# A change to a kernel

A Trainium2 kernel in Tile for eight cores. Each change is traced through the code before it is run; then its result is given, and at the end why.

## The inputs

From the reference program:

~~~python
D_MODEL = 1024
BATCH = 1
SEQ = 1024
DEPTH = 1
GRID_W = 64
CTX_LEN = 256
D_MIX = D_MODEL
D_SSM = D_MIX // 2
SSM_HEADDIM = 64
SSM_HEADS = D_SSM // SSM_HEADDIM
SSM_STATE = 128
SSM_GROUPS = 2
SSM_CONV = 5
SSD_CHUNK = 128
XBC_DIM = D_SSM + 2 * SSM_GROUPS * SSM_STATE
D_CONV = D_MIX - D_SSM
CONV_WIDTH = 31
IN_COLS = D_SSM + XBC_DIM + 2 * SSM_HEADS + 2 * D_CONV
PEER_HEADS = 8
PEER_KEY_DIM = 256
N_KEYS = 128
N_EXPERTS = N_KEYS * N_KEYS
PEER_TOPK = 16
PEER_BLOCK = 128
EPS = 1e-6
kernel_name = "hymba_ssd_conformer_peer_dit_layer"
_first_inputs = setup_float32
~~~

The reference program's inputs, by name, type and shape, before any split over the cores:

~~~text
x: bfloat16 [1, 1024, 1024]
c: bfloat16 [1, 1024]
ctx: bfloat16 [1, 256, 1024]
c_ctx: bfloat16 [1024]
ada_w: bfloat16 [1, 1024, 6144]
ada_b: bfloat16 [1, 6144]
norm1_w: bfloat16 [1, 1024]
norm2_w: bfloat16 [1, 1024]
w_in: bfloat16 [1, 1024, 2576]
ssm_conv_w: bfloat16 [1, 5, 1024]
ssm_conv_b: bfloat16 [1, 1024]
ssm_dt_bias: bfloat16 [1, 2, 8]
ssm_a_log: bfloat16 [1, 2, 8]
ssm_d: bfloat16 [1, 8]
ssm_norm_w: bfloat16 [1, 512]
cfm_conv_w: bfloat16 [1, 31, 512]
cfm_conv_b: bfloat16 [1, 512]
cfm_ln_w: bfloat16 [1, 512]
cfm_ln_b: bfloat16 [1, 512]
w_out: bfloat16 [1, 1024, 1024]
peer_wq: bfloat16 [1, 1024, 2048]
peer_subkeys: bfloat16 [1, 8, 2, 128, 128]
peer_u: bfloat16 [1, 16384, 1024]
peer_v: bfloat16 [1, 16384, 1024]
final_norm_w: bfloat16 [1024]
~~~

## The kernel

This version passes the check below. Parts that the changes do not touch are left out, as marked.

~~~python
import numpy as np
import ml_dtypes
import concourse.bass as bass
import concourse.tile as tile
from concourse import mybir
BF = mybir.dt.bfloat16
F32 = mybir.dt.float32
I32 = mybir.dt.int32
AF = mybir.ActivationFunctionType
OP = mybir.AluOpType
AX = mybir.AxisListType
RG = [list(range(8))]
CAND = [16 // (a + 1) for a in range(8)]
NC = 50
def input_shard_spec():
    ax = ("core_a", "core_b", "hbm")
    return {
        "ada_w": (None, None, ax),
        "ada_b": (None, ax),
        "peer_u": (None, ax, None),
        "peer_v": (None, ax, None),
    }
def _tables():
    i = np.arange(128)
    b = np.zeros((128, 4, 128), np.float32)
# ... lines 26 to 47 left out
def kernel(tc, ins, outs):
    nc = tc.nc
    V, S, G, PE, SP = nc.vector, nc.scalar, nc.gpsimd, nc.tensor, nc.sync
    UNQ = nc.scalar
# ... lines 52 to 59 left out
    with es:
        C = es.enter_context(tc.sbuf_pool(name="const", bufs=1))
        PS = es.enter_context(tc.psum_pool(name="ps", bufs=1))
        P = es.enter_context(tc.sbuf_pool(name="persist", bufs=1))
        def bank(shape, dtype=F32, name="bank", tag="b"):
            return PS.tile(shape, dtype, name=name, tag=tag, bufs=4 if tag == "b" else 2)
        def mm(o, l, r, start, stop):
            PE.matmul(o, l, r, start=start, stop=stop)
        segs, cur = {}, [None, 0]
        def seg(name):
            ins_ = nc.cur_bb.bb.instructions
            if cur[0] is not None:
                segs.setdefault(cur[0], []).extend(ins_[cur[1]:])
            cur[0], cur[1] = name, len(ins_)
        def order(eng, *names, ready=False):
            et = eng.engine
            skip = () if ready else tc._collective_ready_signals
            ls = [[i for i in segs[n] if i.engine == et and i.name not in skip] for n in names]
            ls = [x for x in ls if x]
            for a, b in zip(ls, ls[1:]):
                for i in b:
                    for k in a:
                        tc.add_manual_dep(i, k.name, mybir.DependencyInfo(mybir.DependencyClass.NoSync, mybir.DependencyReason.DATA),
                                          reason="order")
        uid = [0]
        def rsqrt(s0, s1, r, eps):
            uid[0] += 1
            u = uid[0]
            v, y, t = (W.tile([128, 1], F32, name=f"r{c}{u}", tag=f"r{c}1") for c in "vyt")
            V.tensor_scalar(v[r], s0, s1, eps, OP.add, OP.add)
            V.tensor_scalar(y[r].bitcast(I32), v[r].bitcast(I32), -0.5, float(0x5F3759DF), OP.mult, OP.add)
            for _ in range(2):
                V.tensor_tensor(t[r], y[r], y[r], OP.mult)
                V.scalar_tensor_tensor(t[r], t[r], -0.5, v[r], OP.mult, OP.mult)
                V.scalar_tensor_tensor(y[r], t[r], 1.5, y[r], OP.add, OP.mult)
            return y
        cb = C.tile([128, 4, 128], BF, name="cb")
        ci = C.tile([128, 180], I32, name="ci")
        cc = C.tile([128, 16], F32, name="cc")
        ident, iota_b, mskF, mskB = cb[:, 0, :], cb[:, 1, :], cb[:, 2, :], cb[:, 3, :]
        xt = P.tile([128, 1024], BF, name="xt")
        skT = P.tile([128, 16, 128], BF, name="skT")
        xo = P.tile([128, 1024], F32, name="xo")
        g2b = P.tile([128, 1024], BF, name="g2b")
        fwb = P.tile([128, 1024], BF, name="fwb")
        h2T = P.tile([128, 8, 128], BF, name="h2T")
        uvb = P.tile([128, 16384], BF, name="uvb")
        big = P.tile([128, 24576], BF, name="big")
        t16 = P.tile([128, 8192], BF, name="t16")
# ... lines 109 to 119 left out
        M = mx.enter_context(tc.sbuf_pool(name="mixer", bufs=1))
        W = mx.enter_context(tc.sbuf_pool(name="work", bufs=2))
        xw = M.tile([128, 2, 512], BF, name="xw")
        xd = M.tile([128, 2, 512], BF, name="xd")
        ST = M.tile([128, 2, 8, 128], BF, name="ST")
        sc0 = M.tile([128, 128], BF, name="sc0")
        sN = M.tile([128, 128], BF, name="sN")
        sA = M.tile([128, 128], BF, name="sA")
        sB = M.tile([128, 128], BF, name="sB")
        sC = M.tile([17, 256], BF, name="sC")
        sH = M.tile([31, 256], BF, name="sH")
        sD = M.tile([16, 128], BF, name="sD")
        V.memset(sD[:], 0.0)
        xh = W.tile([4, 1024], BF, name="xh", tag="xn", bufs=2)
        rowb = xo[:].bitcast(BF)[0:1, 0:1728]
        srow = M.tile([1, 40], BF, name="srow")
        w_out = M.tile([128, 8, 1024], BF, name="w_out")
# ... lines 137 to 166 left out
        smT = C.tile([128, 50], F32, name="smT")
        ctT = C.tile([128, 22], F32, name="ctT")
        pt = bank([128, 1024], BF)
        PE.transpose(pt[:, 0:22], sc0[0:22, :], cb[0:22, 0, 0:22])
        V.tensor_copy(ctT[:], pt[:, 0:22])
        th = W.tile([128, 16], F32, name="th_c")
        sc2 = C.tile([128, 2, 8], BF, name="sc2")
# ... lines 174 to 180 left out
        hp.__enter__()
        modm = C.tile([128, 6, 2], F32, name="modm")
        moda = C.tile([128, 8, 12], F32, name="moda")
        V.scalar_tensor_tensor(modm[:], pa[:, 0:12].rearrange("p (i c) -> p i c", c=2), 0.5,
                               ctT[:, 16:22].unsqueeze(2).to_broadcast([128, 6, 2]), OP.mult, OP.add)
        hp.__exit__(None, None, None)
        V.tensor_copy(w_x[0:1, 2:6:2, 0], modm[0:1, 0])
        SP.dma_start(w_x[:, 2:4], wv[:, 2:4, 512:1552])
        SP.dma_start(w_x[:, 4:8], wv[:, 4:8, 512:1552])
        def prs(o, ss, eps, V=V):
            p, n = o.shape
            v = W.tile([128, 2], F32, name="pv_", bufs=3)
            V.tensor_scalar(v[0:p, 0:n], ss, eps, None, OP.add)
            quake(o, v[0:p, 0:n], V)
        def quake(o, v, V=V):
            p, n = o.shape
            t = W.tile([128, 2], F32, name="pt_", bufs=3)[0:p, 0:n]
            V.tensor_scalar(o.bitcast(I32), v.bitcast(I32), -0.5, float(0x5F3759DF), OP.mult, OP.add)
            for _ in range(2):
                V.tensor_tensor(t, o, o, OP.mult)
                if V is G:
                    V.tensor_tensor(t, t, v, OP.mult)
                    V.tensor_scalar(t, t, -0.5, 1.5, OP.mult, OP.add)
                    V.tensor_tensor(o, t, o, OP.mult)
                    continue
                V.scalar_tensor_tensor(t, t, -0.5, v, OP.mult, OP.mult)
                V.scalar_tensor_tensor(o, t, 1.5, o, OP.add, OP.mult)
        ssx = C.tile([128, 8], F32, name="ssx")
        rsx = C.tile([128, 8], F32, name="rsx")
        xn = W.tile([128, 1024], BF, name="xn", tag="xn", bufs=2)
        junk = W.tile([128, 1024], BF, name="junk", bufs=1)
        S.activation(junk[:], xt[:], AF.Square, accum_out=ssx[:, 0:1])
        prs(rsx[:, 0:1], ssx[:, 0:1], 1024e-6)
        V.tensor_scalar(xn[:], xt[:], rsx[:, 0:1], 32.0, OP.mult, OP.mult)
        pxs = [bank([128, 4, 128], BF, name="px") for _ in range(2)]
        for k in range(8):
            PE.transpose(pxs[k // 4][:, k % 4, :], xn[:, k * 128:(k + 1) * 128], ident)
        junk = W.tile([128, 1024], BF, name="junk", bufs=1)
        S.activation(junk[0:4], xh[:], AF.Square, accum_out=ssx[0:4, 1:2])
        prs(rsx[0:4, 1:2], ssx[0:4, 1:2], 1024e-6)
        xnh = W.tile([4, 1024], BF, name="xnh", tag="xn", bufs=2)
        V.tensor_scalar(xnh[:], xh[:], rsx[0:4, 1:2], 32.0, OP.mult, OP.mult)
        ph = bank([128, 8, 4], BF, name="ph")
        for k in range(8):
            PE.transpose(ph[:, k, :], xnh[:, k * 128:(k + 1) * 128], cb[0:4, 0, 0:4])
        for q in range(2):
            junk = W.tile([128, 1024], BF, name="junk", bufs=1)
            S.activation(junk[:], ctx[q], AF.Square, accum_out=ssx[:, 2 + q:3 + q])
        prs(rsx[:, 2:4], ssx[:, 2:4], 1024e-6, G)
        with tc.collective(replica_groups=RG, shared_outs=[moda[:]], sems=1) as c1:
            n1 = c1.remote_dma_broadcast_einops(moda[:], modm[:].rearrange("p i c -> p (i c)"),
                                                remote_sem=c1.sems[0], repeat="R p f -> S p R f")
            c1.wait_inc(c1.sems[0], n1, acquire=[moda[:]])
        mod = moda[:].rearrange("p r (i c) -> p (r i) c", c=2)
        pt = bank([128, 1024], BF)
        PE.transpose(pt[:, 0:8], sN[0:8, :], cb[0:8, 0, 0:8])
        n1T = C.tile([128, 8], F32, name="n1T")
        V.tensor_copy(n1T[:], pt[:, 0:8])
        cvT = C.tile([128, 112], F32, name="cvT")
        pt = bank([128, 1024], BF, tag="v")
        PE.transpose(pt[:, 0:40], sB[0:40, :], cb[0:40, 0, 0:40])
        V.tensor_scalar(cvT[:, 0:40], pt[:, 0:40], 0.5, None, OP.mult)
        for j in range(8):
            for k in range(5):
                w1 = cvT[:, k * 8 + j:k * 8 + j + 1]
                if k % 3 == 1:
                    S.activation(dgx[:, j, k], ident, AF.Copy, scale=w1)
                else:
                    V.tensor_scalar(dgx[:, j, k], ident, w1, None, OP.mult)
        pt = bank([128, 1024], BF, tag="u")
        for j in range(2):
            PE.transpose(pt[:, j * 32:j * 32 + 31], sH[:, j * 128:(j + 1) * 128], cb[0:31, 0, 0:31])
        V.tensor_scalar(cvT[:, 40:102].rearrange("p (j k) -> p j k", j=2), pt[:, 0:64].rearrange("p (j k) -> p j k", j=2)[:, :, 0:31], 0.5, None, OP.mult)
        pt = bank([128, 1024], BF, tag="u")
        PE.transpose(pt[:, 0:10], sD[0:10, :], cb[0:10, 0, 0:10])
        V.tensor_scalar(cvT[:, 102:112], pt[:, 0:10], 0.5, None, OP.mult)
        dgc = M.tile([128, 2, 5, 128], BF, name="dgc")
        vvT = C.tile([128, 34], F32, name="vvT")
        pt = bank([128, 1024], BF, tag="u")
        for j in range(2):
            PE.transpose(pt[:, j * 32:j * 32 + 17], sC[:, j * 128:(j + 1) * 128], cb[0:17, 0, 0:17])
        V.tensor_scalar(vvT[:].rearrange("p (j k) -> p j k", j=2), pt[:, 0:64].rearrange("p (j k) -> p j k", j=2)[:, :, 0:17], 0.5, None, OP.mult)
        hlf2 = C.tile([1, 128], BF, name="hlf2")
        one1 = C.tile([35, 128], BF, name="one1")
        hlf1 = C.tile([1, 128], BF, name="hlf1")
        V.memset(hlf1[:], 0.5)
        V.memset(one1[:], 1.0)
        cf = C.tile([128, 5, 128], F32, name="cf")
        triF, triB, sGT, sLT, ones32 = (cf[:, q, :] for q in range(5))
        neg = C.tile([128, 2, 128], BF, name="neg")
# ... lines 271 to 277 left out
        zp = M.tile([128, 2, 18, 64], BF, name="uva")
        V.memset(zp[:, :, 0], 0.0)
        V.memset(zp[:, :, 17], 0.0)
        uph = M.tile([128, 2, 2, 94], BF, name="uph")
        V.memset(uph[:], 0.0)
        xcT = M.tile([128, 2, 260], BF, name="xcT")
# ... lines 284 to 287 left out
        abc = C.tile([128, 16], F32, name="abc")
        dbc = C.tile([128, 8], F32, name="dbc")
# ... lines 290 to 292 left out
        ws1 = C.tile([128, 2, 8], F32, name="ws1")
# ... lines 294 to 303 left out
        uns = [W.tile([128, 1024], BF, name="un", bufs=3) for _ in range(3)]
        for un in uns:
# ... lines 306 to 316 left out
        SP.dma_start(ci[:], d_i[:])
        def diags(dst, src, lo, hi, n):
            for o in range(lo, hi, n):
                m = min(n, hi - o)
                G.tensor_tensor(dst[:, o:o + m], ident.unsqueeze(1).to_broadcast([128, m, 128]),
                                src[:, o:o + m].unsqueeze(2).to_broadcast([128, m, 128]), OP.mult)
# ... lines 323 to 329 left out
        hT = M.tile([128, 8, 132], BF, name="hT")
        seg('hT')
        for k in range(8):
            if k < 4:
                V.tensor_scalar(hT[:, k, 2:130], pxs[0][:, k], ws1[:, 0, k:k + 1], mod[:, k, 0:1], OP.mult, OP.add)
            else:
                S.activation(hT[:, k, 2:130], pxs[1][:, k - 4], AF.Identity, bias=mod[:, k, 0:1], scale=ws1[:, 0, k:k + 1])
        hh = W.tile([128, 8, 4], F32, name="hh", bufs=1)
# ... lines 338 to 346 left out
        for q in range(2):
# ... lines 348 to 350 left out
            xc = W.tile([128, 1024], BF, name="xc", tag="xn", bufs=2)
# ... lines 352 to 354 left out
            for k in range(8):
                PE.transpose(pc[:, k, :], xc[:, k * 128:(k + 1) * 128], ident)
            seg(None)
            pcx.append(pc)
# ... lines 359 to 362 left out
        g1b = M.tile([128, 1024], BF, name="g1b")
        modf = C.tile([128, 16], BF, name="modf")
        V.tensor_copy(modf[:, 0:8], mod[:, 16:24, 0])
        V.tensor_copy(modf[:, 8:16], mod[:, 40:48, 0])
        seg("g1b")
        for w, dst in ((0, g1b),):
            for q in range(2):
                p = bank([128, 512], name="pgb2", tag="u")
# ... lines 371 to 377 left out
        def softplus(o, ps, n):
            ab_ = W.tile([128, 32], F32, name="spa")
            u = W.tile([128, 32], F32, name="spu")
            y = W.tile([128, 32], F32, name="spy")
            e = W.tile([128, 32], F32, name="spe")
            f = W.tile([128, 32], F32, name="spf")
# ... lines 384 to 400 left out
        xbT = M.tile([128, 8, 132], BF, name="xbT")
        for j0 in (0, 3, 6):
# ... lines 403 to 411 left out
            o = xbT[:, j0:j0 + n, :].rearrange("p a b -> p (a b)")
            (S.copy if j0 == 3 else V.tensor_copy)(o, pb[:, 0:n * 132])
            if j0 == 0:
                dt = C.tile([128, 16], F32, name="dt")
                ac = C.tile([128, 16], F32, name="ac")
# ... lines 417 to 422 left out
                acum = C.tile([128, 32], F32, name="acum")
                nac = C.tile([128, 16], F32, name="nac")
                V.tensor_copy(acum[:], pk[:, 0:32])
                V.tensor_scalar(nac[:], acum[:, 0:16], -1.0, None, OP.mult)
                stm = M.tile([128, 8, 132], BF, name="stm")
                ets = C.tile([128, 16], F32, name="ets")
                eac = C.tile([128, 16], F32, name="eac")
                wst = C.tile([128, 16], F32, name="wst")
                t3 = W.tile([128, 16], F32, name="t3", bufs=1)
# ... lines 432 to 436 left out
        def silu2(o, ps, n, tag="th512"):
            t = W.tile([128, 384 if tag == "thc" else 512], F32, name="ths", tag=tag, bufs=1 if tag == "thc" else 2)
            S.activation(t[:, 0:n], ps, AF.Tanh)
            V.scalar_tensor_tensor(o, t[:, 0:n], 1.0, ps, OP.add, OP.mult)
        def conv_t(src, j0, nj, t0, o):
            p = bank([128, 512], name="pcv")
            mm(p[:, 0:nj * 128], hlf1[:], rowb[:, j0 * 128:(j0 + nj) * 128], True, False)
            for j in range(nj):
                for k in range(5):
                    mm(p[:, j * 128:(j + 1) * 128], src[:, j0 + j, t0 + k:t0 + k + 128], dgx[:, j0 + j, k], False, j == nj - 1 and k == 4)
            silu2(o, p[:, 0:nj * 128], nj * 128)
        xs = M.tile([128, 512], BF, name="xs")
        Bn = M.tile([128, 256], BF, name="Bn")
        BCT = M.tile([128, 4, 128], BF, name="BCT")
        conv_t(xbT, 4, 2, 0, Bn[:])
        conv_t(xbT, 0, 4, 0, xs[:])
        def hb(ap):
            return ap.unsqueeze(2).to_broadcast([128, 8, 64])
        v3 = lambda ap: ap.rearrange("p (h c) -> p h c", c=64)
        V.tensor_copy(stm[:, :, 128:132].bitcast(F32), ets[:].rearrange("p (d h) -> p h d", d=2))
        for d in range(2):
            V.tensor_tensor(v3(xw[:, d]), v3(xs[:]), hb(wst[:, d * 8:d * 8 + 8]), OP.mult)
            p = bank([128, 512], name="pst")
            for g in range(2):
                mm(p[:, g * 256:(g + 1) * 256], Bn[:, g * 128:(g + 1) * 128], xw[:, d, g * 256:(g + 1) * 256], True, True)
            (V.tensor_copy if d == 1 else S.copy)(stm[:, :, d * 64:(d + 1) * 64], p[:].rearrange("p (h c) -> p h c", c=64))
        hp.__exit__(None, None, None)
        wo = ins["w_out"][0].rearrange("(k p) c -> p k c", p=128)
        seg("wol")
        V.tensor_copy(w_out[0:1, 0:8:4, 0], stm[0:1, 0, 0:2])
        SP.dma_start(w_out[:, 0:4], wo[:, 0:4])
        SP.dma_start(w_out[:, 4:8], wo[:, 4:8])
        seg(None)
        sk = M.tile([128, 16, 128], BF, name="sk")
        rcv = M.tile([128, 8, 132], BF, name="rcv")
# ... lines 472 to 481 left out
        for i in range(3):
# ... lines 483 to 488 left out
            seg(None)
        pt = bank([128, 1024], BF, tag="u")
        PE.transpose(pt[:, 0:20], sA[0:20, :], cb[0:20, 0, 0:20])
        V.tensor_copy(smT[:, 0:8], pt[:, 0:8])
        lnh = C.tile([128, 12], F32, name="lnh")
        V.tensor_scalar(lnh[:], pt[:, 8:20], 0.5, None, OP.mult)
        catT = M.tile([128, 8, 128], BF, name="catT")
        hp = tc.high_priority(offset=3000)
        hp.__enter__()
        for q in range(2):
            for k in range(8):
                o = hcT[:, k, q * 128:(q + 1) * 128]
                if q == 0:
                    V.tensor_scalar(o, pcx[q][:, k], ws1[:, 1, k:k + 1], mod[:, k, 1:2], OP.mult, OP.add)
                else:
                    S.activation(o, pcx[q][:, k], AF.Identity, bias=mod[:, k, 1:2], scale=ws1[:, 1, k:k + 1])
        pd = bank([128, 512], name="pdc", tag="v")
# ... lines 506 to 510 left out
        dtc = C.tile([128, 2, 16], F32, name="dtc")
        acc = C.tile([128, 2, 16], F32, name="acc")
# ... lines 513 to 521 left out
        wsc = C.tile([128, 4, 8], F32, name="wsc")
        wc = C.tile([128, 4], F32, name="wc")
# ... lines 524 to 531 left out
        hp.__enter__()
        seg('ctx2')
        pxc = bank([128, 2, 256], name="pxc")
        for j, m in ((0, 128), (1, 64)):
            for k in range(8):
                mm(pxc[0:m, j], w_c[:, k, j * 128:j * 128 + m], hcT[:, k], k == 0, k == 7)
            (V.tensor_copy if j == 0 else S.copy)(xcT[0:m, j, 2:258], pxc[0:m, j])
        p = bank([128, 512], name="pcvc")
        for q in range(2):
# ... lines 541 to 546 left out
        xbc = M.tile([128, 2, 192], BF, name="xbc")
# ... lines 548 to 550 left out
        xwc = M.tile([128, 2, 2, 64], BF, name="xwc")
# ... lines 552 to 554 left out
        snd = M.tile([128, 8, 2, 64], BF, name="snd")
# ... lines 556 to 570 left out
        thg = W.tile([128, 512], F32, name="thg", tag="thg", bufs=1)
        um = M.tile([128, 2, 128], BF, name="um")
        seg('um')
        S.activation(thg[:], pgb[:], AF.Tanh, scale=0.5)
        V.scalar_tensor_tensor(um[:].rearrange("p a t -> p (a t)"), thg[:, 256:512], 1.0, pga[:, 256:512], OP.add, OP.mult)
        seg(None)
        seg("c2")
        with tc.collective(replica_groups=RG, shared_outs=[zp[:]], sems=1, stream="c2") as c2:
            n2 = c2.remote_dma_broadcast_einops(zp[:, :, 1:17, :].rearrange("p k r c -> p k (r c)"), um[:],
                                                remote_sem=c2.sems[0], repeat="R p k t -> S p k (R t)")
            c2.wait_inc(c2.sems[0], n2, acquire=[zp[:]])
        seg(None)
        hp.__exit__(None, None, None)
# ... lines 584 to 591 left out
        hp.__enter__()
        seg('rec')
        et = rcv[:, :, 128:132].bitcast(F32)
        for n in range(7):
# ... lines 596 to 601 left out
        sin = M.tile([128, 8, 2, 64], BF, name="sin")
# ... lines 603 to 613 left out
        UT = [k3(u) for u in UTs]
        id2 = M.tile([128, 128], BF, name="id2")
        def put(e, un, eng, ident=ident):
            p = bank([128, 8, 128], BF, name="put", tag="u")
            for k in range(8):
                PE.transpose(p[:, k], un[:, k * 128:(k + 1) * 128], ident)
            (S.copy if eng == 0 else V.tensor_copy)(UT[e], p[:])
        def un_load(q, un, e):
            q.dma_start(un, ins["peer_u"][0, e * 128:(e + 1) * 128, :])
        seg("xd")
        for d in range(2):
            V.tensor_tensor(v3(xd[:, d]), v3(xs[:]), hb(dt[:, d * 8:d * 8 + 8]), OP.mult)
        y0 = fwb[:].bitcast(F32)
        V.tensor_tensor(v3(y0), v3(xs[:]), hb(dbc[:]), OP.mult)
        seg(None)
        for k in range(8):
            seg("fold0" if k < 1 else "fold")
            for q in range(2):
                G.tensor_tensor(w_out[:, k, q * 512:(q + 1) * 512], w_out[:, k, q * 512:(q + 1) * 512], g1b[:, q * 512:(q + 1) * 512], OP.mult)
        seg(None)
        hp = tc.high_priority(offset=2000)
        hp.__enter__()
        seg('prb')
        for d in range(2):
            for q in range(2):
                p = bank([128, 4, 128], name="prb")
                mm(p[:], one1[32:35], rw[:, q * 4:q * 4 + 4, d * 128:(d + 1) * 128], True, False)
                mm(p[:], ident, neg[:, d].unsqueeze(1).to_broadcast([128, 4, 128]), False, True)
                for h in range(4):
                    c = d * 8 + q * 4 + h
                    S.activation(ST[:, d, q * 4 + h], p[:, h], AF.Exp, bias=nac[:, c:c + 1])
        V.memset(hlf2[:], 0.5)
        seg(None)
        seg('pz')
        pz = bank([128, 512], name="pz")
        for k in range(8):
            mm(pz[:], hT[:, k, 2:130], w_z[:, k], k == 0, k == 7)
        thz = W.tile([128, 512], F32, name="thz", tag="th512")
        zs = M.tile([128, 512], BF, name="zs")
        S.activation(thz[:], pz[:], AF.Tanh, scale=0.5)
        V.scalar_tensor_tensor(zs[:], thz[:], 1.0, pz[:], OP.add, OP.mult)
        seg(None)
        seg('pbct')
        p = bank([128, 512], name="pbct")
        for j in range(4):
            o = p[:, j * 128:(j + 1) * 128]
# ... lines 660 to 663 left out
        seg(None)
        seg('pbc')
        pbc = bank([128, 512], name="pbc")
        for g in range(2):
            mm(pbc[:, g * 128:(g + 1) * 128], BCT[:, g], BCT[:, 2 + g], True, True)
        BC = M.tile([128, 2, 128], BF, name="BC")
        S.copy(BC[:].rearrange("p g l -> p (g l)"), pbc[:, 0:256])
        for d in range(2):
            for q in range(2):
                V.tensor_tensor(ST[:, d, q * 4:q * 4 + 4], ST[:, d, q * 4:q * 4 + 4], BC[:, q].unsqueeze(1).to_broadcast([128, 4, 128]), OP.mult)
        seg(None)
        seg('pyd')
        ez = M.tile([128, 2, 512], BF, name="ez")
        for d in range(2):
            V.tensor_tensor(v3(ez[:, d]), v3(zs[:]), hb(eac[:, d * 8:d * 8 + 8]), OP.mult)
        pyd = bank([128, 512], name="pyd")
        for h in range(8):
            for d in range(2):
                mm(pyd[:, h * 64:(h + 1) * 64], ST[:, d, h], xd[:, d, h * 64:(h + 1) * 64], d == 0, d == 1)
        V.tensor_tensor(y0, y0, pyd[:], OP.add)
        V.tensor_tensor(y0, y0, zs[:], OP.mult)
        seg(None)
        hp.__exit__(None, None, None)
        lu = [big[:, 16384 + i * 1024:17408 + i * 1024] for i in range(8)]
        seg("lds")
        lv = big[:, 16384:24576].rearrange("p (e d) -> p e d", e=8)
# ... lines 690 to 699 left out
        with tc.high_priority(offset=4000):
            seg('poff')
            for d in range(2):
                po = bank([128, 512], name="poff")
                for g in range(2):
                    mm(po[:, g * 256:(g + 1) * 256], BCT[:, 2 + g], sin[:, g * 4:g * 4 + 4, d], g == 0, g == 1)
                yt = W.tile([128, 512], F32, name="yt", tag="th512")
                V.tensor_tensor(yt[:], po[:], ez[:, d], OP.mult)
                V.tensor_tensor(y0, y0, yt[:], OP.add)
            seg(None)
            seg('gn')
            gy = y0
            ssg = C.tile([128, 2], F32, name="ssg")
            rg = C.tile([128, 2], F32, name="rg")
            for g in range(2):
                junk = W.tile([128, 1024], BF, name="junk", bufs=1)
                S.activation(junk[:, 0:256], gy[:, g * 256:(g + 1) * 256], AF.Square, accum_out=ssg[:, g:g + 1])
            prs(rg[:], ssg[:], 1024e-6)
            gn = h2T[:].rearrange("p k t -> p (k t)")[:, 512:1024]
            for g in range(2):
                V.tensor_scalar(gn[:, g * 256:(g + 1) * 256], gy[:, g * 256:(g + 1) * 256], rg[:, g:g + 1], 32.0, OP.mult, OP.mult)
            seg(None)
            seg('pgt')
            pgt = bank([128, 4, 128], BF, name="pgt")
            for j in range(4):
                PE.transpose(pgt[:, j], gn[:, j * 128:(j + 1) * 128], ident)
            V.tensor_tensor(catT[:, 0:4], pgt[:], lnh[:, 8:12].unsqueeze(2).to_broadcast([128, 4, 128]), OP.mult)
            seg(None)
        pcf = bank([128, 512], name="pcf", tag="v")
        pch = bank([128, 2, 2, 64], name="pch", tag="v")
        for j in range(2):
            seg("pch%d" % j)
            for k in range(31):
                mm(pch[:, j], dgh[:, j * 31 + k], uph[:, j, :, k:k + 64], k == 0, k == 30)
        seg(None)
        seg('pcf')
        mm(pcf[:], one1[0:1], rowb[:, 1024:1536], True, False)
        cvh = M.tile([128, 256], BF, name="cvh")
        V.tensor_copy(cvh[:], pch[:].rearrange("p a b c -> p (a b c)"))
        for j in range(2):
            mm(pcf[:, j * 128:(j + 1) * 128], cvh[:, j * 128:(j + 1) * 128], ident, False, False)
        for j in range(2):
            for k in range(17):
                mm(pcf[:, 256 + j * 128:384 + j * 128], zp[:, j, k:k + 2, :], dgv[:, j * 17 + k], False, j == 1 and k == 16)
        seg(None)
        seg('ln')
        st = W.tile([128, 6], F32, name="bnst")
        mv = W.tile([128, 2], F32, name="mv")
        rl = W.tile([128, 1], F32, name="rl")
        seg("bn")
        V.bn_stats(st[:], pcf[:])
        seg("ln")
        V.bn_aggr(mv[:], st[:])
        prs(rl[:], mv[:, 1:2], 1e-6)
        ln = h2T[:].rearrange("p k t -> p (k t)")[:, 0:512]
        V.tensor_scalar(ln, pcf[:], mv[:, 0:1], rl[:, 0:1], OP.subtract, OP.mult)
        seg(None)
        seg('plt')
        plt = bank([128, 4, 128], BF, name="plt", tag="v")
        for j in range(4):
            PE.transpose(plt[:, j], ln[:, j * 128:(j + 1) * 128], ident)
        seg(None)
        seg('lt')
        lt = W.tile([128, 4, 128], F32, name="lt", tag="th512")
        ltt = W.tile([128, 4, 128], F32, name="ltt", tag="th512")
        for j in range(4):
            V.tensor_scalar(lt[:, j], plt[:, j], lnh[:, j:j + 1], lnh[:, 4 + j:5 + j], OP.mult, OP.add)
        S.activation(ltt[:], lt[:], AF.Tanh)
        V.scalar_tensor_tensor(catT[:, 4:8].rearrange("p a b -> p (a b)"), ltt[:].rearrange("p a b -> p (a b)"), 1.0,
                               lt[:].rearrange("p a b -> p (a b)"), OP.add, OP.mult)
        seg(None)
        ws2 = C.tile([128, 8], F32, name="ws2")
        V.scalar_tensor_tensor(ws2[:], mod[:, 32:40, 0], 1.0, smT[:, 0:8], OP.add, OP.mult)
        V.tensor_scalar(ws2[:], ws2[:], 32.0, None, OP.mult)
        with tc.high_priority(offset=-2000):
            seg("put0")
            for e in range(3):
                put(e, uns[e], 0)
            seg(None)
        with tc.high_priority(offset=-1000):
            for i, e in enumerate((3, 4, 5, 11, 12, 13, 14, 15)):
                seg("put1" if i < 2 else "pt%d" % e)
                put(e, lu[i], 0 if i < 2 else i % 2)
            seg(None)
        seg("ring")
        ring = [W.tile([128, 1024], BF, name="un", bufs=3) for _ in range(3)]
        for i in range(3):
            un_load(SP, ring[i][:], 6 + i)
        seg(None)
        pops = []
        for q in range(2):
            seg("pops%d" % q)
            p = bank([128, 512], name="pop")
            sl = slice(q * 512, (q + 1) * 512)
            mm(p[:], ident, xt[:, sl], True, False)
            for k in (0, 1, 2, 3):
                mm(p[:], catT[:, k], w_out[:, k, sl], False, False)
            pops.append(p)
        seg(None)
        with tc.high_priority(offset=4000):
            ss2 = C.tile([128, 4], F32, name="ss2")
            seg('popc')
            for q in range(2):
                p = pops[q]
                sl = slice(q * 512, (q + 1) * 512)
                for k in (4, 5, 6, 7):
                    mm(p[:], catT[:, k], w_out[:, k, sl], False, k == 7)
                junk = W.tile([128, 1024], BF, name="junk", bufs=1)
                S.activation(junk[:, 0:512], p[:], AF.Square, accum_out=ss2[:, q:q + 1])
            seg(None)
            seg('n2')
            V.tensor_scalar(ss2[:, 2:3], ss2[:, 0:1], ss2[:, 1:2], 1024e-6, OP.add, OP.add)
            quake(ss2[:, 3:4], ss2[:, 2:3])
            xn2 = W.tile([128, 1024], BF, name="xn2", tag="xn", bufs=2)
            V.tensor_scalar(xn2[:, 0:512], pops[0][:], ss2[:, 3:4], None, OP.mult)
            S.activation(xn2[:, 512:1024], pops[1][:], AF.Copy, scale=ss2[:, 3:4])
            ph2 = [bank([128, 4, 128], BF, name="ph2", tag="v") for _ in range(2)]
            for k in range(8):
                PE.transpose(ph2[k // 4][:, k % 4, :], xn2[:, k * 128:(k + 1) * 128], ident)
            for k in range(8):
                if k < 4:
                    V.tensor_scalar(h2T[:, k], ph2[0][:, k], ws2[:, k:k + 1], mod[:, 24 + k, 0:1], OP.mult, OP.add)
                else:
                    S.activation(h2T[:, k], ph2[1][:, k - 4], AF.Identity, bias=mod[:, 24 + k, 0:1], scale=ws2[:, k:k + 1])
            for q in range(2):
                V.tensor_copy(xo[:, q * 512:(q + 1) * 512], pops[q][:])
            seg(None)
# ... lines 827 to 835 left out
        with tc.high_priority(offset=0):
            for q in range(2):
                seg("psk%d" % q)
                p = bank([128, 8, 128], BF, name="psk", tag="u")
                for k in range(8):
                    PE.transpose(p[:, k], sk[:, q * 8 + k], id2[:])
                S.copy(skT[:, q * 8:(q + 1) * 8], p[:])
                seg(None)
        with tc.high_priority(offset=0):
            for i in range(3):
                seg("pt%d" % (6 + i))
                put(6 + i, ring[i], i % 2, id2[:])
                seg(None)
        for e in (9, 10):
            un = W.tile([128, 1024], BF, name="un", bufs=3)
            un_load(SP, un[:], e)
            seg("pt%d" % e)
            put(e, un, e % 2, id2[:])
            seg(None)
        mx.close()
        R = es.enter_context(tc.sbuf_pool(name="peer", bufs=1, reuse_waits="tile"))
        W = es.enter_context(tc.sbuf_pool(name="work2", bufs=2, reuse_waits="tile"))
        qT = R.tile([128, 16, 128], BF, name="qT", tag="qi")
        for m in range(4):
            p = bank([128, 4, 128], name="pq")
            for i in range(4):
                seg("q%d" % (m * 4 + i))
                for k in range(8):
                    c0 = (m * 4 + i) * 128
                    mm(p[:, i], wq[:, k, c0:c0 + 128], h2T[:, k], k == 0, k == 7)
            seg(None)
            (V.tensor_copy if m % 2 == 0 else S.copy)(qT[:, m * 4:m * 4 + 4], p[:])
        order(V, "hT", "xc")
        order(PE, "pxb0", "pc", "pxb3")
        order(V, "dgv", "rec")
        order(V, "xd", "um", "rec", "pz", "pbct", "pbc", "pyd", "poff", "bn", "gn", "n2")
        order(PE, "ctx2", "phc")
        order(PE, "ctx2", "prb", "pz", "pbct", "pch0", "pbc", "pch1", "pyd", "poff", "pcf", "put0", "pgt", "pops0", "plt", "pops1", "popc", "put1", "n2")
        order(S, "ctx2", "um", "prb")
        order(S, "wsc", "prb")
        order(S, "gn", "put0", "lt", "popc", "put1", "n2")
        order(SP, "rw", "wol", "lv", "sk", "wq", "ring")
        order(G, "fold0", "c2", "c4", "fold")
        order(G, "c4", "c5", ready=True)
        fill = ["pt%d" % e for e in (5, 11, 12, 13, 14, 15)] + ["psk0", "psk1"] + ["pt%d" % e for e in (6, 7, 8, 9, 10)]
        seq = ["n2"]
        for i in range(16):
            seq += ["q%d" % i] + fill[i:i + 1]
        order(PE, *seq)
        order(S, "n2", "pt5")
        order(V, "n2", "pt11")
        sv = R.tile([128, 16, 16], F32, name="sv")
        for m in range(4):
            p = bank([128, 4, 128], name="psc")
            for i in range(4):
                mm(p[:, i], qT[:, m * 4 + i], skT[:, m * 4 + i], True, True)
            pk_ = W.tile([128, 4, 128], I32, name="spk", bufs=1)
            V.scalar_tensor_tensor(pk_[:], p[:].bitcast(I32), -128, ci[:, 0:128].unsqueeze(1).to_broadcast([128, 4, 128]),
                                   OP.bitwise_and, OP.bitwise_or)
            for i in range(4):
                x = pk_[:, i].bitcast(F32)
                a = m * 4 + i
                tm = W.tile([128, 128], F32, name="tm", bufs=4)
                V.max(sv[:, a, 0:8], x)
                V.match_replace(tm[:], sv[:, a, 0:8], x, -3.0e38)
                V.max(sv[:, a, 8:16], tm[:])
        ii = R.tile([128, 256], I32, name="ii")
        i12 = R.tile([128, 8, 2, 16], BF, name="i12")
        V.tensor_scalar(ii[:], sv[:].rearrange("p a b -> p (a b)").bitcast(I32), 127, None, OP.bitwise_and)
        V.tensor_copy(i12[:].rearrange("p a b c -> p (a b c)"), ii[:])
        cand = R.tile([128, 8, NC], F32, name="cand")
# ... lines 907 to 913 left out
        cp = R.tile([128, 8, NC], I32, name="cp")
        V.scalar_tensor_tensor(cp[:], cand[:].bitcast(I32), -256, ci[:, 128:128 + NC].unsqueeze(1).to_broadcast([128, 8, NC]),
                               OP.bitwise_and, OP.bitwise_or)
        best = R.tile([128, 8, 16], F32, name="best")
        for h in range(8):
            x = cp[:, h].bitcast(F32)
            tm = W.tile([128, NC], F32, name="tm2", bufs=4)
# ... lines 921 to 923 left out
        gt = R.tile([128, 8, 16], F32, name="gt")
        gs = R.tile([128, 8], F32, name="gs")
# ... lines 926 to 929 left out
        trp = R.tile([128, 3, 128], BF, name="trp")
        V.tensor_tensor(trp[:, 2].rearrange("p (h k) -> p h k", h=8), gt[:], gs[:].unsqueeze(2).to_broadcast([128, 8, 16]), OP.mult)
        ab = R.tile([128, 2, 128], I32, name="ab")
        abf = R.tile([128, 2, 128], BF, name="abf")
# ... lines 934 to 940 left out
        iot = R.tile([128, 128, 16], BF, name="iot", tag="qi")
# ... lines 942 to 953 left out
        for q in range(3):
            PE.transpose(ptr[:, q], trp[:, q], ident)
        trT = R.tile([128, 3, 128], BF, name="trT")
        V.tensor_copy(trT[:], ptr[:])
        Gr = []
        for j in range(4):
# ... lines 960 to 973 left out
            gr = R.tile([128, 8, 512], BF, name=f"gr{j}")
# ... lines 975 to 979 left out
        A = R.tile([128, 16, 8, 128], BF, name="A")
        UO = (0, 1, 2, 3, 4, 5, 11, 12, 13, 14, 15, 6, 7, 8, 9, 10)
# ... lines 982 to 986 left out
                S.activation(A[:, e, hf * 4:hf * 4 + 4, :], p[:].rearrange("p (r t) -> p r t", r=4), AF.Gelu)
        G.tensor_tensor(g2b[:].rearrange("p (k c) -> p k c", c=128), ident.unsqueeze(1).to_broadcast([128, 8, 128]),
                        modf[:, 8:16].unsqueeze(2).to_broadcast([128, 8, 128]), OP.mult)
        Vt = []
        for e in UO:
            SP.dma_start(UTs[e], ins["peer_v"][0, e * 128:(e + 1) * 128, :])
        Vt = UTs
        SP.dma_start(fwb[:], ins["final_norm_w"][:].partition_broadcast(128))
        G.tensor_scalar(fwb[:], fwb[:], 32.0, None, OP.mult)
        fin = late[:, 8192:16384].rearrange("p (r d) -> p r d", r=8)
        yo = xo
        yf = late[:, 0:2048].bitcast(F32)
        so = R.tile([128, 1024], BF, name="so")
        ssf = R.tile([128, 2], F32, name="ssf")
        mh = R.tile([128, 1], F32, name="mh")
        G.memset(mh[:], -0.5)
        ov = out[0].rearrange("(r j t) d -> j t r d", j=4, t=32)
        def thalf(j, rj, q):
            r = slice(32 * j, 32 * j + 32)
            sl = slice(q * 512, (q + 1) * 512)
            x = rj[:, :, q * 128:(q + 1) * 128]
            seg(f"ts{j}{q}")
            for n in (4, 2):
                V.tensor_tensor(x[:, 0:n], x[:, 0:n], x[:, n:2 * n], OP.add)
            seg(None)
        def tmul(j, rj, q):
            r = slice(32 * j, 32 * j + 32)
            sl = slice(q * 512, (q + 1) * 512)
            x = rj[:, :, q * 128:(q + 1) * 128]
            seg(f"tp{j}{q}")
            p = bank([128, 512], name="pfin")
            for d in range(4):
                for s in range(2):
                    PE.matmul(p[r, d * 128:(d + 1) * 128], x[:, s, d * 32:(d + 1) * 32], g2b[:, (4 * q + d) * 128:(4 * q + d + 1) * 128],
                              start=s == 0, stop=s == 1, tile_position=(0, 32 * j))
            seg(f"tm{j}{q}")
            V.tensor_tensor(yo[r, sl], p[r], xo[r, sl], OP.add)
            S.activation(so[r, sl], yo[r, sl], AF.Square, accum_out=ssf[r, q:q + 1])
            V.tensor_tensor(yf[r, sl], yo[r, sl], fwb[r, sl], OP.mult)
            if q == 0:
                V.tensor_scalar(ssf[r, 0:1], ssf[r, 0:1], 1024e-6, None, OP.add)
            seg(None)
        def tend(j):
            r = slice(32 * j, 32 * j + 32)
            seg(f"te{j}")
            G.tensor_scalar(ssf[r, 1:2], ssf[r, 1:2], ssf[r, 0:1], None, OP.add)
            G.tensor_tensor(ssf[r, 1:2], ssf[r, 1:2], mh[r], OP.pow)
            V.tensor_scalar(so[r], yf[r], ssf[r, 1:2], None, OP.mult)
            seg(f"ag{j}")
            with tc.collective(replica_groups=RG, shared_outs=[fin[r]], sems=1, stream="ag") as cj:
                nj = cj.remote_dma_broadcast_einops(fin[r], so[r], remote_sem=cj.sems[0], repeat="R p f -> S p R f")
                cj.wait_inc(cj.sems[0], nj, acquire=[fin[r]])
            seg(None)
            SP.dma_start(ov[j], fin[r])
        def a2a(j, h, lo, hi):
            sj = e4[j % 2].rearrange("p (r f) -> p r f", r=8)[:, :, lo:hi]
            rj = e4[2 + j % 2].rearrange("p (r f) -> p r f", r=8)[:, :, lo:hi]
            seg(f"a2a{j}{h}")
            with tc.collective(replica_groups=RG, shared_outs=[rj], sems=1, stream=f"a2a{h}") as cj:
                nj = cj.remote_dma_broadcast_einops(rj, sj, remote_sem=cj.sems[0], rearrange="R p S f -> S p R f")
                cj.wait_inc(cj.sems[0], nj, acquire=[rj])
            seg(None)
        RJ = [e4[2 + j % 2].rearrange("p (r f) -> p r f", r=8) for j in range(4)]
        for j in range(4):
# ... lines 1051 to 1056 left out
            for d in range(0, 8, 2):
# ... lines 1058 to 1070 left out
                seg(f"ev{j}{d}")
                (S.copy if d % 4 == 0 or j == 3 and d == 6 else V.tensor_copy)(sj[:, :, d:d + 2, :].rearrange("p r d t -> p d r t"), p[:])
                seg(None)
                if j == 3 and d == 2:
                    a2a(3, 0, 0, 128)
            if j < 3:
                a2a(j, 0, 0, 256)
            else:
                a2a(3, 1, 128, 256)
        tmul(3, RJ[3], 0)
# ... lines 1081 to 1083 left out
        for j in range(1, 4):
            order(PE, f"v{j}4", f"tp{j - 1}0", f"tp{j - 1}1", f"v{j}6")
            order(V, f"ev{j}2", f"ts{j - 1}0", f"ts{j - 1}1", f"tm{j - 1}0", f"tm{j - 1}1", *(["ts30"] if j == 3 else []), f"te{j - 1}", *([f"ev{j}6"] if j < 3 else []))
            order(G, f"ag{j - 1}", f"a2a{j}{j // 3}")
        order(PE, "v36", "tp30")
        order(S, "tm20", "tm21", "ev36")
        order(V, "te2", "tm30", "ts31", "tm31")
~~~

## The check

Each version is built for the chip and then run in the instruction-level simulator with its race detector on. The run must end, and the outputs must be finite and agree with the reference within bounds. A version can fail by a data race, a semaphore race, a deadlock, NaN or inf, wrong values, a read of memory that it has not written, or a refusal by the build. The simulator fills memory that was never written with NaN and refuses most reads of bytes that still belong to an earlier tile. Tile gives a tile its slot at its first write; tiles of one tag take their slots in the order in which the code first writes them, while other ready work may be reordered; a deadlock over slots is found when the kernel is built.

## Change 1, to the kernel above

~~~diff
--- before.py
+++ after.py
@@ -192,6 +192,13 @@
             v = W.tile([128, 2], F32, name="pv_", bufs=3)
             V.tensor_scalar(v[0:p, 0:n], ss, eps, None, OP.add)
             quake(o, v[0:p, 0:n], V)
+        mh = C.tile([128, 2], F32, name="mh")
+        G.memset(mh[:], -0.5)
+        def grs(o, ss, eps):
+            p, n = o.shape
+            v = W.tile([128, 2], F32, name="pv_", bufs=3)
+            G.tensor_scalar(v[0:p, 0:n], ss, eps, None, OP.add)
+            G.tensor_tensor(o, v[0:p, 0:n], mh[0:p, 0:n], OP.pow)
         def quake(o, v, V=V):
             p, n = o.shape
             t = W.tile([128, 2], F32, name="pt_", bufs=3)[0:p, 0:n]
@@ -627,9 +634,10 @@
         V.tensor_tensor(v3(y0), v3(xs[:]), hb(dbc[:]), OP.mult)
         seg(None)
         for k in range(8):
-            seg("fold0" if k < 1 else "fold")
             for q in range(2):
-                G.tensor_tensor(w_out[:, k, q * 512:(q + 1) * 512], w_out[:, k, q * 512:(q + 1) * 512], g1b[:, q * 512:(q + 1) * 512], OP.mult)
+                i = k * 2 + q
+                seg(("fold0" if i < 2 else "fold") if i < 4 else "vf%d" % ((i >= 7) + (i >= 12)))
+                (G if i < 4 else V).tensor_tensor(w_out[:, k, q * 512:(q + 1) * 512], w_out[:, k, q * 512:(q + 1) * 512], g1b[:, q * 512:(q + 1) * 512], OP.mult)
         seg(None)
         hp = tc.high_priority(offset=2000)
         hp.__enter__()
@@ -714,7 +722,7 @@
             for g in range(2):
                 junk = W.tile([128, 1024], BF, name="junk", bufs=1)
                 S.activation(junk[:, 0:256], gy[:, g * 256:(g + 1) * 256], AF.Square, accum_out=ssg[:, g:g + 1])
-            prs(rg[:], ssg[:], 1024e-6)
+            grs(rg[:], ssg[:], 1024e-6)
             gn = h2T[:].rearrange("p k t -> p (k t)")[:, 512:1024]
             for g in range(2):
                 V.tensor_scalar(gn[:, g * 256:(g + 1) * 256], gy[:, g * 256:(g + 1) * 256], rg[:, g:g + 1], 32.0, OP.mult, OP.mult)
@@ -750,7 +758,7 @@
         V.bn_stats(st[:], pcf[:])
         seg("ln")
         V.bn_aggr(mv[:], st[:])
-        prs(rl[:], mv[:, 1:2], 1e-6)
+        grs(rl[:], mv[:, 1:2], 1e-6)
         ln = h2T[:].rearrange("p k t -> p (k t)")[:, 0:512]
         V.tensor_scalar(ln, pcf[:], mv[:, 0:1], rl[:, 0:1], OP.subtract, OP.mult)
         seg(None)
@@ -779,7 +787,7 @@
         with tc.high_priority(offset=-1000):
             for i, e in enumerate((3, 4, 5, 11, 12, 13, 14, 15)):
                 seg("put1" if i < 2 else "pt%d" % e)
-                put(e, lu[i], 0 if i < 2 else i % 2)
+                put(e, lu[i], int(e == 14))
             seg(None)
         seg("ring")
         ring = [W.tile([128, 1024], BF, name="un", bufs=3) for _ in range(3)]
@@ -809,7 +817,7 @@
             seg(None)
             seg('n2')
             V.tensor_scalar(ss2[:, 2:3], ss2[:, 0:1], ss2[:, 1:2], 1024e-6, OP.add, OP.add)
-            quake(ss2[:, 3:4], ss2[:, 2:3])
+            G.tensor_tensor(ss2[:, 3:4], ss2[:, 2:3], mh[:, 0:1], OP.pow)
             xn2 = W.tile([128, 1024], BF, name="xn2", tag="xn", bufs=2)
             V.tensor_scalar(xn2[:, 0:512], pops[0][:], ss2[:, 3:4], None, OP.mult)
             S.activation(xn2[:, 512:1024], pops[1][:], AF.Copy, scale=ss2[:, 3:4])
@@ -868,22 +876,22 @@
         order(V, "hT", "xc")
         order(PE, "pxb0", "pc", "pxb3")
         order(V, "dgv", "rec")
-        order(V, "xd", "um", "rec", "pz", "pbct", "pbc", "pyd", "poff", "bn", "gn", "n2")
+        order(V, "xd", "um", "rec", "vf0", "pz", "vf1", "pbct", "vf2", "pbc", "pyd", "poff", "bn", "gn", "n2")
         order(PE, "ctx2", "phc")
-        order(PE, "ctx2", "prb", "pz", "pbct", "pch0", "pbc", "pch1", "pyd", "poff", "pcf", "put0", "pgt", "pops0", "plt", "pops1", "popc", "put1", "n2")
+        order(PE, "ctx2", "prb", "pz", "pbct", "pch0", "pbc", "pch1", "pyd", "poff", "pcf", "put0", "pgt", "plt", "pt5", "pops0", "pt11", "pops1", "pt12", "popc", "put1", "pt13", "n2")
         order(S, "ctx2", "um", "prb")
         order(S, "wsc", "prb")
-        order(S, "gn", "put0", "lt", "popc", "put1", "n2")
+        order(S, "gn", "put0", "pt5", "lt", "pt11", "pt12", "popc", "put1", "pt13", "n2")
         order(SP, "rw", "wol", "lv", "sk", "wq", "ring")
         order(G, "fold0", "c2", "c4", "fold")
         order(G, "c4", "c5", ready=True)
-        fill = ["pt%d" % e for e in (5, 11, 12, 13, 14, 15)] + ["psk0", "psk1"] + ["pt%d" % e for e in (6, 7, 8, 9, 10)]
+        fill = ["pt%d" % e for e in (14, 15)] + ["psk0", "psk1"] + ["pt%d" % e for e in (6, 7, 8, 9, 10)]
         seq = ["n2"]
         for i in range(16):
             seq += ["q%d" % i] + fill[i:i + 1]
         order(PE, *seq)
-        order(S, "n2", "pt5")
-        order(V, "n2", "pt11")
+        order(S, "n2", "pt15")
+        order(V, "n2", "pt14")
         sv = R.tile([128, 16, 16], F32, name="sv")
         for m in range(4):
             p = bank([128, 4, 128], name="psc")
@@ -998,8 +1006,6 @@
         yf = late[:, 0:2048].bitcast(F32)
         so = R.tile([128, 1024], BF, name="so")
         ssf = R.tile([128, 2], F32, name="ssf")
-        mh = R.tile([128, 1], F32, name="mh")
-        G.memset(mh[:], -0.5)
         ov = out[0].rearrange("(r j t) d -> j t r d", j=4, t=32)
         def thalf(j, rj, q):
             r = slice(32 * j, 32 * j + 32)
@@ -1030,7 +1036,7 @@
             r = slice(32 * j, 32 * j + 32)
             seg(f"te{j}")
             G.tensor_scalar(ssf[r, 1:2], ssf[r, 1:2], ssf[r, 0:1], None, OP.add)
-            G.tensor_tensor(ssf[r, 1:2], ssf[r, 1:2], mh[r], OP.pow)
+            G.tensor_tensor(ssf[r, 1:2], ssf[r, 1:2], mh[r, 0:1], OP.pow)
             V.tensor_scalar(so[r], yf[r], ssf[r, 1:2], None, OP.mult)
             seg(f"ag{j}")
             with tc.collective(replica_groups=RG, shared_outs=[fin[r]], sems=1, stream="ag") as cj:
~~~

### Trace

1. The diff, hunk by hunk.
 - Pool `C` gains `mh`, [128, 2] F32, set to -0.5 by GpSimd. The new `grs` uses tag `pv_` and a GpSimd `pow`.
 - The fold of `w_out` by `g1b` is split: i = 0..3 on GpSimd, i = 4..15 on VectorE under `vf0`, `vf1`, `vf2`.
 - `rg` and `rl` now come from `grs`.
 - In the `lu` loop, evacuation moves to ScalarE except for e == 14.
 - `ss2[:, 3:4]` comes from a GpSimd `pow`.
 - The VectorE, PE and ScalarE `order` lists change, and so do `fill` and the two lists after `n2`.
 - The late `mh` in pool `R` goes, and `tend` reads `mh[r, 0:1]`.

2. `mh`: is it written before it is read? `G.memset(mh[:], -0.5)` covers all 128 partitions and both columns. The reads are `mh[0:p, 0:n]` with (p, n) = (128, 2) for `rg` and (128, 1) for `rl`, then `mh[:, 0:1]`, and `mh[r, 0:1]` for r = 0..31 up to 96..127. The tile has one buffer in `C`, which stays open past `mx.close()`. The removed `R` tile leaves no other reader of its name. The writer covers every read.

3. Are the `grs` operands legal on GpSimd? `ssg`, `mv`, `pv_`, `mh`, `rg` and `rl` are all SBUF tiles, as is `ss2`. The Trainium skill's PSUM page says GpSimd cannot touch PSUM; the two instructions that do read PSUM, `V.bn_stats(st[:], pcf[:])` and the `ln` scaling, stay on VectorE. The add and the `pow` keep each partition on its own core, and Tile orders the value written by one and read by the other. For `rg`, the value is (sum + 1024e-6)^-0.5, later times 32; `quake` approximated the same function. For `rl` it is (var + 1e-6)^-0.5. Meaning is unchanged.

4. Does `pv_` with 3 buffers jam? In the code `rg`'s tile comes before `rl`'s, each dead after its `pow`. The VectorE list puts `bn` before `gn`, but `bn` holds only `bn_stats`; `ln`'s `grs` is not in it. No inversion is visible.

5. The fold by hand. i = 0, 1 (k = 0): `fold0`. i = 2, 3 (k = 1): `fold`. i = 4, 5, 6: `vf0`. i = 7..11: `vf1`. i = 12..15: `vf2`. Last trip: i = 15, k = 7, q = 1, columns 512..1023. All 16 halves are covered once. Each name is set by `seg` before its instruction, and each is in the VectorE list. The inputs are the `wol` DMAs and `g1b`, and the readers are the `pops` and `popc` matmuls, later in the code. Could `vf0` wait on something behind it? It follows `rec` and precedes `pz`; `w_out`'s load does not depend on `pz`. That closes. VectorE and GpSimd share an SBUF interface, which the SBUF page of the Trainium skill describes as blocking, not corrupting.

6. The `put` tiles. `p = bank([128, 8, 128], BF, name="put", tag="u")` takes one of two slots of tag `u`. The code writes them in this order: `put0` for e = 0, 1, 2; then the tuple `(3, 4, 5, 11, 12, 13, 14, 15)`. The name is `"put1" if i < 2 else "pt%d" % e`, so i = 0, 1 give e = 3, 4 under `put1`; i = 2 is `pt5`, i = 3 `pt11`, i = 4 `pt12`, i = 5 `pt13`. After them come `psk0`, `psk1`, then 6, 7, 8, 9, 10. The tuple is not altered by the diff.

7. The old PE list against that order: `put0` … `popc`, `put1`, `n2`, then `q0`, `pt5`, `q1`, `pt11` and onward. For tag `u` this gives 0, 1, 2, 3, 4, 5, 11, 12, …, the code's order.

8. The new PE list: `put0`, `pgt`, `plt`, `pt5`, `pops0`, `pt11`, `pops1`, `pt12`, `popc`, `put1`, `pt13`, `n2`. For tag `u` this asks 0, 1, 2, 5, 11, 12, 3, 4, 13. Is that only a preference? `order` runs over each adjacent pair and calls `tc.add_manual_dep(i, k.name, ...)` for every i in the later and k in the earlier segment, so each is a dependency. The PE transposes for e = 3 depend on those of `popc`, these on `pt12`, these on `pops1`, `pt11`, `pops0`, `pt5`. No segment in the chain is empty on PE: a `put` has 8 transposes and each `pops` has five matmuls.

9. The slots. After `put0`, e = 1 and e = 2 hold the two `u` slots until ScalarE copies them out; then slots free up. The next `u` tile to be first written must be e = 3, since tiles of one tag get their first write in code order. Its first transpose needs `popc`, and through it `pt5`. The `pt5` tile may be first written only after those of e = 3 and e = 4. So e = 3 waits for e = 5, and e = 5 waits for e = 3. Would a free slot help? No: the cycle is between order of first writes and the added edges, not the number of slots.

10. Could another edge break it? The ScalarE list says the same: `put0`, `pt5`, `lt`, `pt11`, `pt12`, `popc`, `put1`, `pt13`, `n2`, so the copy of e = 3 also follows that of e = 5. `high_priority(offset=-1000)` covers both and only ranks ready work. The left-out lines cannot rename these segments, since the `seg` and `put` lines are printed.

11. The other tags under the new lists. Tag `v`: `plt` before `ph2` (`n2`), as in the code. Tag `b`: `pgt`, `pops0`, `pops1`, as in the code. Tail: `pt14`, `pt15`, `psk0`, `psk1`, 6..10, again in code order; e = 14 is copied by VectorE and `order(V, "n2", "pt14")` matches. Only `put1` is out of place.

12. Weighing. `mh`, `grs`, the split fold and the moved evacuations close. The inversion of `put1` (e = 3, 4) behind `pt5`, `pt11`, `pt12` within tag `u` is a cycle on every schedule and is met while the kernel is being scheduled, before any value is computed. The forecast is a deadlock over the `u` slots, found at build time.

Verdict before the run: it deadlocks (chance of passing: 4 in 100).

### Result

The version deadlocked.

~~~text
concourse.bass_interp.DeadlockException: Deadlock detected!
Tile un_1433 (needed by I-1434, InstDMACopy from kernel.py::629) is waiting for a slot of tag 'un' (without tag= or offset=, a tile's tag is its name) of pool 'work' (bufs=3); all of that tag's slots are held by un_1320, un_1321, un_1322.
If the tiles on a line above must be live at the same time, raise bufs= for their tag or give some of them another tag.
Core 0, ins I-1205, InstActivation from kernel.py::775 deadlocked waiting for instruction I-1269, InstTensorCopy from kernel.py::627 to start in instruction I-1205
Core 0, ins I-1206, InstTensorScalarPtr from kernel.py::776 deadlocked waiting for instruction I-1205, InstActivation from kernel.py::775 to complete in instruction I-1206
Core 0, ins I-1241, InstMatmult from kernel.py::626 deadlocked waiting for instruction I-1347, InstMatmult from kernel.py::67 to start in instruction I-1241
Core 0, ins I-1241, InstMatmult from kernel.py::626 deadlocked waiting for instruction I-1340, InstMatmult from kernel.py::67 to start in instruction I-1241
Core 0, ins I-1241, InstMatmult from kernel.py::626 deadlocked waiting for instruction I-1339, InstMatmult from /op
~~~

## Trying a fix

Steps 8 and 9 found it. I-1241 (line 626) is e = 3's first transpose, waiting for `popc` matmuls I-1347, I-1340, I-1339 (line 67). I-1205, `lt`'s Tanh, waits for I-1269, e = 5's copy. un_1433, e = 9's load, waits behind the ring tiles. The message is cut.

~~~diff
--- before.py
+++ after.py
@@ -786,5 +786,5 @@
             seg(None)
         with tc.high_priority(offset=-1000):
-            for i, e in enumerate((3, 4, 5, 11, 12, 13, 14, 15)):
+            for i, e in ((2, 5), (3, 11), (4, 12), (0, 3), (1, 4), (5, 13), (6, 14), (7, 15)):
                 seg("put1" if i < 2 else "pt%d" % e)
                 put(e, lu[i], int(e == 14))
~~~

Tag `u` is now first written as 0, 1, 2, 5, 11, 12, 3, 4, 13, 14, 15, the order of the PE and ScalarE lists, and each `lu[i]` keeps its e, so no data moves. Walking two slots through both lists finds every copy reachable. The space total is unchanged. What remains is a second fault hidden by the deadlock, in the folds, the `pow` paths or overlaps that rest on left-out lines; that weighs less than the closed cycle. Chance of passing: 85 in 100.

The patched version passed the check.

The run confirms that writing e = 5, 11, 12 before e = 3, 4 removes the cycle, and that no second fault was hidden behind it in the simulator; the patched version was not run on a chip. The patch cures the fault for the check and adds no order. Every `order` list, the split fold, `grs` and the evacuations stay, so nothing of the change is given up. No hunk of it was tested alone.

## Why change 1 failed

The deciding rule comes from the check's text: tiles of one tag are first written in code order, and `put` gives every transposed tile tag `u`. An `order` edge is a dependency, so a list that puts the first write of a later tile of the tag ahead of that of an earlier one closes a cycle. Before the change the PE list ended in `put1`, `n2`, and `pt5` came after `q0`, which is the code's order.

On a chip. The build stops while the instructions are being ordered, so no program exists and nothing reaches a chip.

The trace in hindsight. Steps 6 to 9 decided it, on printed lines alone: the code order of tag `u` set against the new PE edges. Step 10 has the ScalarE half; of that list the message shows only the edge from `pt5` to `lt`, where I-1205 waits for e = 5's copy. Step 5 is false where it says of the fold segments "each is in the VectorE list": `vf0`, `vf1`, `vf2` are, while `fold0` and `fold` stand in the GpSimd list; the outcome is unaffected. The message names `un`, not `u`; the trace did not foresee that line, which follows from the same cycle. The patched version's pass, with `grs`, `mh` and the split fold unchanged, agrees in the simulator with what steps 2 to 5 conclude about correctness.

To carry over. When a change reorders segments through manual dependencies, list for each tag the order in which the code first writes its tiles and compare it with the new chain; a grouped segment name such as `put1` moves all its tiles at once. A slot named in the deadlock message may be only a consequence.
